# A change to a kernel

A Trainium2 kernel in raw Bass. Each change is traced through the code before it is run; then its result is given, and at the end why.

## The inputs

From the reference program:

~~~python
D_MODEL = 2048
BATCH = 1
SEQ = 256
DEPTH = 1
MIX_WIDTH = D_MODEL
MLA_WIDTH = D_MODEL // 2
HGRN_WIDTH = MIX_WIDTH - MLA_WIDTH
MLA_HEADS = 8
MLA_V_DIM = MLA_WIDTH // MLA_HEADS
MLA_NOPE_DIM = 128
MLA_ROPE_DIM = 64
MLA_Q_RANK = D_MODEL // 4
MLA_KV_RANK = D_MODEL // 8
ROPE_BASE = 10000.0
Q_BLOCK = 128
HGRN_HEADS = 8
HGRN_KEY_DIM = 128
HGRN_VAL_DIM = HGRN_WIDTH // HGRN_HEADS
HGRN_QK_WIDTH = HGRN_HEADS * HGRN_KEY_DIM
HGRN_CHUNK = 64
D_FF = 4 * D_MODEL
NORM_EPS = 1e-6
N_MOD = 6
IN_WIDTH = MLA_Q_RANK + MLA_KV_RANK + MLA_ROPE_DIM + 3 * HGRN_QK_WIDTH + 2 * HGRN_WIDTH
GRID_W = 64
WIN_R = 8
WIN_C = 16
ATTN_HEADS = 8
HEAD_DIM = 128
D_ATTN = ATTN_HEADS * HEAD_DIM
D_CONV = D_MODEL // 2
CONV_WIDTH = 31
CONV_PAD = CONV_WIDTH // 2
D_FF_2 = -(-8 * D_MODEL // (3 * 256)) * 256
EPS = 1e-6
IN_SPLITS = [D_ATTN, D_ATTN, D_ATTN, D_CONV, D_CONV, D_MODEL, D_MODEL]
N_IN = sum(IN_SPLITS)
_drawn_inputs = setup_inputs
def setup_inputs(seed=0):
    out = dict(first_inputs(seed))
    for name, value in second_inputs(seed + 1).items():
        if name != "x":
            out[name + "_2"] = value
    return out
def setup_inputs(seed=0):
    import zlib
    import numpy as np
    out = dict(_drawn_inputs(seed))
    spreads = {}
    factors = {'post_mix_g': 2.77,
     'pre_mlp_g': 2.831,
     'post_mlp_g': 2.819,
     'q_norm_g': 8.0,
     'kv_norm_g': 5.683,
     'hgrn_norm_g': 12.739,
     'hgrn_lb_logits_fwd': 3.093,
     'hgrn_lb_logits_bwd': 3.414,
     'rpb_2': 2.677,
     'conv_ln_b_2': 3.74,
     'b_dw_2': 2.782}
    for name, (base, spread) in spreads.items():
        noise = np.random.default_rng([zlib.crc32(name.encode()), seed]).standard_normal(out[name].shape)
        drawn = base * np.exp(spread * noise) if base else spread * noise
        out[name] = __import__('jax').numpy.asarray(drawn.astype(out[name].dtype))
    for name, factor in factors.items():
        out[name] = (out[name] * factor).astype(out[name].dtype)
    return out
~~~

## The kernel

This version passes the check below. Parts that the changes do not touch are left out, as marked.

~~~python
from contextlib import ExitStack
import numpy as np
import concourse.bass as bass
from concourse import mybir
F32 = mybir.dt.float32
F32R = mybir.dt.float32r
I32 = mybir.dt.int32
U8 = mybir.dt.uint8
ALU = mybir.AluOpType
ACT = mybir.ActivationFunctionType
AX = mybir.AxisListType
P = 128
T = 256
D = 2048
DT = D // P
HEADS = 8
KT = 4
CW = 256
NK = 2
NW = 512
SLOTS = 4
MW = 1024
SECTION_PIECES = 2 * DT
MOD_SLOTS = 4
EPS = 1e-6
Q_RANK, KV_RANK, ROPE = 512, 256, 64
# ... lines 27 to 75 left out
class Linear:
    def __init__(self, w, act, row_tile=0, row_tiles=DT, col0=0, width=CW, tiles=(0, P), out=None,
                 kind="plain", step=CW, tmp=None):
        self.w, self.act, self.row_tile, self.row_tiles = w, act, row_tile, row_tiles
        self.col0, self.width, self.tiles, self.out, self.kind = col0, width, tiles, out, kind
        self.step, self.tmp = step, tmp
        self.by_token = kind == "tokens"
        depth = NK if self.by_token else KT
        self.chunks = [(k, min(depth, row_tiles - k)) for k in range(0, row_tiles, depth)]
class Side:
    def __init__(self, rows, section, pieces):
        self.rows, self.section, self.pieces, self.width = rows, section, pieces, MW // rows
class Phase:
    def __init__(self, name, iters, body, side=None):
        self.name, self.iters, self.body, self.side = name, iters, body, side
        self.chunks = [(b, k0, kn) for b, (lin, _, _) in enumerate(body) for k0, kn in lin.chunks]
        self.n_chunks = len(self.chunks)
        self.n_panels = len(body)
        self.slot_uses = [sum(j % SLOTS == s for j in range(self.n_chunks)) for s in range(SLOTS)]
def plan_sides(phases):
    pieces = products = 0
    for ph in phases:
        if ph.side:
            ph.side.piece0, ph.side.product0 = pieces, products
            assert ph.side.rows * ph.iters == DT and pieces % MOD_SLOTS == 0
            pieces += ph.side.pieces * ph.iters
            products += ph.side.pieces * ph.side.rows * ph.iters
def plan(phases, uses):
    chunks, uses, panels, extras = 0, list(uses), 0, 0
    last = [None] * SLOTS
    for ph in phases:
        ph.chunk0, ph.use0, ph.panel0, ph.extra0 = chunks, list(uses), panels, extras
        ph.last_before = list(last)
        for s in range(SLOTS):
            uses[s] += ph.slot_uses[s] * ph.iters
        ph.n_extra = sum(EXTRA[lin.kind] for lin, _, _ in ph.body)
        extras += ph.n_extra * ph.iters
        assert ph.iters == 1 or ph.n_panels % 2 == 0
        panels += ph.n_panels * ph.iters
        for j in range(ph.n_chunks):
            last[j % SLOTS] = chunks + (ph.iters - 1) * ph.n_chunks + j
        chunks += ph.n_chunks * ph.iters
    return phases
def build(nc, d, out):
    ctx = ExitStack()
    with ctx:
# ... lines 122 to 131 left out
        def sem(name):
            return ctx.enter_context(nc.semaphore(name))
        w_raw = place("w_raw", [P, SLOTS, KT, CW], F32)
        w_hi = place("w_hi", [P, SLOTS, KT, CW], F32R)
        w_lo = place("w_lo", [P, SLOTS, KT, CW], F32R)
        wide = [t[:].rearrange("p s k n -> p s (k n)").rearrange("p s (k n) -> p s k n", n=NW)
                for t in (w_raw, w_hi, w_lo)]
# ... lines 139 to 159 left out
        ps = ctx.enter_context(nc.psum_tensor("ps", [P, 8, 512], F32))
# ... lines 161 to 165 left out
        w_mod_slots = w_raw[:].rearrange("p s k n -> p s (k n)")
# ... lines 167 to 218 left out
            return Linear(*a, **k)
        in_h = lin(w_in, acts, col0=832, out=proj[:, 7:47, :])
        in_m = lin(w_in, acts, out=proj[:, 0:6, :])
        in_r = lin(w_in, acts, col0=704, width=P, tiles=(0,), out=proj[:, 6:7, :])
        uq = lin(d["w_uq"][0], lat, row_tiles=4, width=192, step=192, tiles=(0, ROPE),
                 out=q1[:].rearrange("p h two t -> p (h two) t"))
        ukv = lin(d["w_ukv"][0], lat[:, 4:6], row_tiles=2,
                  out=kv1[:].rearrange("p h two t -> p (h two) t"))
        w_o = lin(d["w_out"][0], acts, out=y1)
        up = [lin(d["w_up"][0], acts, col0=h * D_FF // 2, out=ff1, kind="relu2", tmp=tmp1 if h else tmp_up)
              for h in range(2)]
        down = [lin(d["w_down"][0], ff1, row_tile=h * ff_half, row_tiles=ff_half, out=ym1,
                    kind="add" if h else "plain", tmp=tmp1) for h in range(2)]
        in_2 = lin(d["w_in_2"][0], acts, out=pr2)
        att_o = lin(d["w_attn_o_2"][0], heads_2, row_tiles=8, out=gate2[:, 0:16, :], kind="gated", tmp=tmp2)
        conv_o = lin(d["w_conv_o_2"][0], acts[:, 8:16], row_tiles=8, out=gate2[:, 0:16, :],
                     kind="gated_add", tmp=tmp2)
        out_2 = lin(d["w_out_2"][0], acts, out=y2)
        gate_l = lin(d["w_gate_up_2"][0], acts, out=None, kind="gate", tmp=tmp3)
        up_l = lin(d["w_gate_up_2"][0], acts, col0=ug, out=ff2, kind="up", tmp=tmp3)
        down2 = lin(d["w_down_2"][0], ff2, row_tiles=D_FF2 // P, width=NW, step=NW, out=y_tok, kind="tokens")
        phases = plan([
            Phase("in_h", 8, [(in_h, 0, 2), (in_h, 1, 2)], Side(2, 2, 8)),
            Phase("in_m", 1, [(in_h, 16, 0), (in_h, 17, 0), (in_h, 18, 0), (in_h, 19, 0),
                              (in_m, 0, 0), (in_m, 1, 0), (in_m, 2, 0), (in_r, 0, 0)]),
            Phase("uq", 2, [(uq, i, 4) for i in range(4)]),
            Phase("ukv", 2, [(ukv, i, 4) for i in range(4)]),
            Phase("w_o", panels // 2, [(w_o, 0, 2), (w_o, 1, 2)], Side(4, 4, 8)),
            Phase("up_0", 8, [(up[0], 0, 2), (up[0], 1, 2)], Side(2, 5, 4)),
            Phase("down_0", panels // 2, [(down[0], 0, 2), (down[0], 1, 2)]),
            Phase("up_1", 8, [(up[1], 0, 2), (up[1], 1, 2)]),
            Phase("down_1", panels // 2, [(down[1], 0, 2), (down[1], 1, 2)]),
            Phase("in_c", 4, [(in_2, 12, 2), (in_2, 13, 2)]),
            Phase("in_qk", 4, [(in_2, 0, 2), (in_2, 1, 2)]),
            Phase("in_v", 1, [(in_2, 8 + i, 0) for i in range(4)]),
            Phase("in_g", 1, [(in_2, 20 + i, 0) for i in range(16)]),
            Phase("att_o", 1, [(att_o, i, 0) for i in range(panels)]),
            Phase("conv_o", panels // 2, [(conv_o, 0, 2), (conv_o, 1, 2)]),
            Phase("out_2", panels // 2, [(out_2, 0, 2), (out_2, 1, 2)]),
            Phase("gate_up", D_FF2 // CW, [(gate_l, 0, 1), (up_l, 0, 1)]),
            Phase("down_2", 1, [(down2, i, 0) for i in range(D // NW)]),
        ], uses=[DT] * SLOTS)
        plan_sides(phases)
# ... lines 262 to 268 stand in the diff
        mod_products = sem("mod_products")
        mod_landed = [sem(f"mod_landed{s}") for s in range(MOD_SLOTS)]
        side_products = sem("side_products")
        mod_mm = sem("mod_mm")
        mods_done = sem("mods_done")
        extra = sem("extra")
        sigmoid_ready = sem("sigmoid_ready")
        def chunk_seq(ph, it, j):
            return ph.chunk0 + it * ph.n_chunks + j
        def freed(ph, it, j, first):
            if j >= SLOTS:
                return chunk_seq(ph, it, j - SLOTS) + 1
            if first:
# ... lines 282 to 287 stand in the diff
            return ph.side.piece0 + it * ph.side.pieces + i
        def side_all(name):
            s = by_name[name].side
            return s.product0 + s.rows * s.pieces * by_name[name].iters
        def pieces_at(ph, j):
            every = ph.n_chunks // ph.side.pieces if ph.side else 1
            return [j // every] if ph.side and j % every == every - 1 else []
        def extra_seq(ph, it, b):
            return ph.extra0 + it * ph.n_extra + sum(EXTRA[x.kind] for x, _, _ in ph.body[:b])
        def bank_pair(ph, b):
            return (ph.panel0 + b) % 2
        def summed_all(name):
            ph = by_name[name]
            return ph.panel0 + ph.n_panels * ph.iters
        def extra_all(name):
            ph = by_name[name]
            return ph.extra0 + ph.n_extra * ph.iters
        def column(name, i=0, n=1):
            return cols[:, COLUMN[name] + i:COLUMN[name] + i + n]
        class Count:
            def __init__(self, sem_, base=0):
                self.sem, self.base = sem_, base
            def __call__(self, n):
                return self.sem, self.base + n
        UNITS = 2 * HEADS
        ATT_STEPS = UNITS + 3
        shared = {}
        def count(name, steps):
            if name not in shared:
                shared[name] = [sem(name), 0]
            c = Count(*shared[name])
            shared[name][1] += steps
            return c
        class Norm:
            def __init__(self, src, tiles, dim, bank=5):
                self.src, self.tiles, self.dim, self.bank = src, tiles, dim, bank
                self.squared = count("norm_squared", tiles)
                self.added = count("norm_added", tiles)
                self.stat = count("norm_stat", 3)
        class Apply:
            def __init__(self, src, tiles, gain, dst, shift=None):
                self.src, self.tiles, self.gain, self.dst, self.shift = src, tiles, gain, dst, shift
                self.scaled = count("apply_scaled", tiles)
# ... lines 331 to 383 left out
        out_norm = {"w_o": n_y1, "down_1": n_m1, "out_2": n_y2}
        def panel_written(ph, it, b):
            if ph.body[b][0].kind == "add":
# ... lines 387 to 397 left out
        diag_mm, diag_moved = map(sem, ("diag_mm", "diag_moved"))
        ho_stat, ln_stat = Count(sem("ho_stat")), Count(sem("ln_stat"))
        hv_turned, hv_moved = Count(sem("hv_turned")), Count(sem("hv_moved"))
        level_mm, level_selected, level_updated, off_mm, off_moved = map(
            sem, ("level_mm", "level_selected", "level_updated", "off_mm", "off_moved"))
        ho_mm, ho_moved, ho_sq, ho_sum, hg_sig, hg_gate, h_out, h_hi, h_lo = map(
            sem, ("ho_mm", "ho_moved", "ho_sq", "ho_sum", "hg_sig", "hg_gate", "h_out", "h_hi", "h_lo"))
        pos_landed, angles, sines, rot_mm, rot_done = map(
            sem, ("pos_landed", "angles", "sines", "rot_mm", "rot_done"))
        bias_landed, bias_mm, bias_done, cb_sig, z_done, conv_step = map(
            sem, ("bias_landed", "bias_mm", "bias_done", "cb_sig", "z_done", "conv_step"))
        ln_mm, ln_mean, ln_center, ln_sq, ln_norm, ln_bias, ln_sig, gates_sig = map(
            sem, ("ln_mm", "ln_mean", "ln_center", "ln_sq", "ln_norm", "ln_bias", "ln_sig",
                  "gates_sig"))
        x_tok_turned, x_tok_moved, g_row_landed, panel_squared, half_weighed = map(
            sem, ("x_tok_turned", "x_tok_moved", "g_row_landed", "panel_squared", "half_weighed"))
        sq_sum, sq_root, sq_inv, out_ready, out_stored = map(
            sem, ("sq_sum", "sq_root", "sq_inv", "out_ready", "out_stored"))
        bias_rows = bias[:].rearrange("p s h i c -> p (s h i c)").rearrange("p (n w) -> p n w", w=512)
        block = ctx.enter_context(nc.Block())
        @block.sync
        def _(sp):
            sp.dma_start(consts[:, :], d["consts"]).then_inc(loads, 16)
            for dst, src in vector_loads(d, v_rows, early=True):
                sp.dma_start(dst, src).then_inc(loads, 16)
            def mod_piece(section, pair, s):
                rows = bass.ds(pair * (2 * P) + (s // 2) * P, P)
                col = section * D + (s % 2) * MW
                sp.dma_start(w_mod_slots[:, s, :], w_mod[rows, col:col + MW]).then_inc(landed[s], 16)
            for section in range(2):
                for s in range(SLOTS):
                    if section:
                        sp.wait_ge(mod_products, SECTION_PIECES - SLOTS + s + 1)
                    mod_piece(section, 0, s)
                if section == 0:
                    for half in range(2):
                        sp.dma_start(x_nat[:, half, :], d["x"][0, half * P:(half + 1) * P, :]).then_inc(x_loads, 16)
                with sp.Fori(1, DT // 2) as pair:
                    for s in range(SLOTS):
                        sp.wait_ge(mod_products, pair * SLOTS + (section * SECTION_PIECES - SLOTS + s + 1))
                        mod_piece(section, pair, s)
            def chunk(ph, it, j, first):
                b, k0, kn = ph.chunks[j]
# ... lines 441 to 447 stand in the diff
                panel = p0 + it * stride
                src = lin_.w[row:row + kn * P, bass.ds(panel * lin_.step + lin_.col0, lin_.width)]
                slot = j % SLOTS
                to = wide[0][:, slot, 0:kn, :] if lin_.by_token else w_raw[:, slot, 0:kn, 0:lin_.width]
                sp.dma_start(to, src.rearrange("(k p) n -> p k n", p=P)).then_inc(landed[slot], 16)
            def side(ph, it, i, first):
                s = ph.side
                n = piece_seq(ph, it, i)
                if not (first and n < MOD_SLOTS):
                    before = s.product0 + (it * s.pieces + (i + 1 - MOD_SLOTS)) * s.rows
                    if first and i < MOD_SLOTS:
                        before = s.product0
                    sp.wait_ge(side_products, before)
                col = s.section * D + i * s.width
                src = w_mod[bass.ds(it * (s.rows * P), s.rows * P), col:col + s.width]
                sp.dma_start(mod_w[:, i % MOD_SLOTS, :].rearrange("p (k n) -> p k n", k=s.rows),
                             src.rearrange("(k p) n -> p k n", p=P)).then_inc(mod_landed[i % MOD_SLOTS], 16)
            for ph in phases:
                if ph.name == "w_o":
                    sp.wait_ge(h_lo, 1)
                for j in range(ph.n_chunks):
                    chunk(ph, 0, j, True)
                    for i in pieces_at(ph, j):
                        side(ph, 0, i, True)
                if ph.iters > 1:
                    with sp.Fori(1, ph.iters) as it:
                        for j in range(ph.n_chunks):
                            chunk(ph, it, j, False)
                            for i in pieces_at(ph, j):
                                side(ph, it, i, False)
            for g in range(8):
                half, quarter = divmod(g, 4)
                cut = slice(quarter * NW, (quarter + 1) * NW)
                sp.wait_ge(out_ready, g + 1)
                sp.dma_start(out[0, half * P:(half + 1) * P, cut], y_tok[:, half, cut]).then_inc(out_stored, 16)
            sp.wait_ge(out_stored, 8 * 16)
        @block.gpsimd
        def _(pool):
# ... lines 486 to 494 stand in the diff
                    src = bass.AP(d["rpb_2"].tensor,
                                  (i - r + WIN_R - 1) * RPB_W + WIN_C - 1 - (GRID_W - 1),
# ... lines 497 to 502 stand in the diff
        def _(pe):
            def panel(ph, it, b, first, opens=False):
                lin_ = ph.body[b][0]
                seq, pair = panel_seq(ph, it, b), bank_pair(ph, b)
                if not (first and ph.panel0 + b < 2):
                    pe.wait_ge(summed, seq - 1)
                ids = chunk_ids(ph, b)
# ... lines 510 to 516 stand in the diff
                        kk = k0 + k
                        at_first, at_last = j == ids[0] and k == 0, j == ids[-1] and k == kn - 1
                        for n, c in enumerate(lin_.tiles):
                            hi = w_hi[:, slot, k, c:c + P]
                            lo = w_lo[:, slot, k, c:c + P]
                            bank = 2 * pair + n
                            pe.matmul(ps[:, bank, :], hi, lin_.act[:, kk, :, :], start=at_first,
                                      stop=False, skip_group_check=True)
                            mm = pe.matmul(ps[:, bank, 0:T], lo, lin_.act[:, kk, 0, :], start=False,
                                           stop=at_last, skip_group_check=True)
                    mm.then_inc(chunk_used, 1)
                    beside(ph, j)
                if ph.name in out_norm and not first:
                    n = out_norm[ph.name]
                    for i in range(2):
                        done = (it * 2 + (b - 2)) * 2 + i
                        pe.wait_ge(*n.squared(done + 1))
                        pe.matmul(ps[:, 5, 0:T], ones[:, :], ring[:, 2 * b + i, :], stop=False,
                                  start=opens and b == i == 0,
                                  skip_group_check=True).then_inc(n.added.sem, 1)
            def token_panel(ph, b):
                lin_ = ph.body[b][0]
                seq, pair = panel_seq(ph, 0, b), bank_pair(ph, b)
                pe.wait_ge(summed, seq - 1)
                if b >= 2:
                    pe.wait_ge(panel_squared, 2 * (b - 1))
                ids = chunk_ids(ph, b)
# ... lines 544 to 550 stand in the diff
                        at_first, at_last = j == ids[0] and k == 0, j == ids[-1] and k == kn - 1
                        hi, lo = wide[1][:, slot, k, :], wide[2][:, slot, k, :]
                        for half in range(2):
                            o = ps[:, 2 * pair + half, :]
                            a_hi, a_lo = (lin_.act[:, k0 + k, i, half * P:(half + 1) * P] for i in range(2))
                            pe.matmul(o, a_hi, hi, start=at_first, stop=False)
                            pe.matmul(o, a_hi, lo, start=False, stop=False)
                            mm = pe.matmul(o, a_lo, hi, start=False, stop=at_last)
                    mm.then_inc(chunk_used, 1)
                    beside(ph, j)
            def turn_residual(g):
                half, quarter = divmod(g, 4)
                if g >= 4:
                    pe.wait_ge(x_tok_moved, g - 3)
                for i in range(4):
                    mm = pe.transpose(ps[:, 4 + g % 4, i * P:(i + 1) * P],
                                      x_res[:, 4 * quarter + i, half * P:(half + 1) * P], ident)
                mm.then_inc(x_tok_turned, 1)
            def relu_tiles(name):
                return lambda k: (extra, by_name[name].extra0 + 3 * (k // 2))
            ready = {
                "in_h": a_x1.lo, "up_0": a_x2.lo, "in_c": a_x3.lo, "gate_up": a_x4.lo,
                "w_o": lambda k: att1.lo(min(k, HEADS)), "att_o": att2.lo,
                "conv_o": lambda k: s_conv.lo(k // 2), "out_2": lambda k: s_merged.lo(k // 2),
                "down_0": relu_tiles("up_0"), "down_1": relu_tiles("up_1"),
                "down_2": lambda k: (extra, by_name["gate_up"].extra0 + 4 * (k // 2)),
            }
            def norm(n, first=0):
                for k in range(first, n.tiles):
                    pe.wait_ge(*n.squared(k + 1))
                    pe.matmul(ps[:, n.bank, 0:T], ones[:, :], ring[:, k % 4, :], start=k == 0,
                              stop=k == n.tiles - 1, skip_group_check=first > 0).then_inc(n.added.sem, 1)
            def turn_values(tiles, done):
                for i in range(2 * HEADS):
                    half, h = divmod(i, HEADS)
                    pe.transpose(ps[:, 4 + i // 4, (i % 4) * P:(i % 4 + 1) * P],
                                 tiles[:, h, half * P:(half + 1) * P], ident).then_inc(done.sem, 1)
            def attention_step(a, scores, u):
                def pv(h):
                    pe.wait_ge(*a.moved(2 * h + 2))
                    if h >= 1:
                        pe.wait_ge(*a.lo(h))
                    for s in range(2):
# ... lines 594 to 619 left out
            def beside(ph, j):
                if ph.name == "in_m" and j % 2 == 1 and j < 2 * N_STEPS - 1:
                    level_step((j + 1) // 2)
                if ph.name == "in_v" and j % 2 == 1 and j < 13:
                    bias_step((j + 3) // 2)
                if ph.name == "in_g" and j % 3 == 2 and (j + 1) // 3 < ATT_STEPS:
                    attention_step(att2, scores_2, (j + 1) // 3)
                if ph.name == "down_2" and j >= 24 and j % 2 == 0 and (j - 24) // 2 < 8:
                    turn_residual((j - 24) // 2)
                if ph.name == "att_o" and 1 <= j <= 4:
# ... lines 630 to 665 left out
            def hgrn_start():
# ... lines 667 to 669 left out
                for h in range(HEADS):
                    for half in range(2):
                        i = 2 * h + half
                        cut = slice(half * P, (half + 1) * P)
                        pe.matmul(ps[:, 4 + i // 4, (i % 4) * P:(i % 4 + 1) * P], qb[:, h, cut],
                                  hq[:, h, cut], start=True, stop=True).then_inc(diag_mm, 1)
# ... lines 676 to 721 left out
            def before_in_m():
                pe.wait_ge(summed, summed_all("in_h"))
                pe.wait_ge(side_products, side_all("in_h"))
# ... lines 725 to 728 left out
            def before_uq():
                pe.wait_ge(summed, summed_all("in_m"))
# ... lines 731 to 733 left out
            def before_w_o():
                pe.wait_ge(summed, summed_all("ukv"))
                pe.wait_ge(h_lo, 1)
                for first_, tiles, n in ((0, proj[ROPE:P, 6:7, :], 1), (1, q1, 4)):
                    for i in range(n):
                        rhs = proj[ROPE:P, 6, :] if n == 1 else q1[ROPE:P, 2 * i:2 * i + 2, 1, :]
                        width = T if n == 1 else 2 * T
                        if n == 4 and i == 0:
                            pe.wait_ge(rot_done, 3)
                        pe.matmul(ps[ROPE:P, i, 0:width], consts[ROPE:P, C_RT:C_RT + ROPE], rhs,
                                  start=True, stop=True).then_inc(rot_mm, 1)
                turn_values(att1.v, att1.v_turned)
                def scores(h, half, o):
                    q_ = slice(half * P, (half + 1) * P)
# ... lines 748 to 753 left out
            def before_up_0():
                pe.wait_ge(summed, summed_all("w_o"))
                norm(n_y1, DT - 4)
                pe.wait_ge(side_products, side_all("w_o"))
                sum_mods(mod_acc, 2)
                norm(n_x2)
            def before_down_0():
                pe.wait_ge(side_products, side_all("up_0"))
                sum_mods(mod_acc, 2)
            def before_in_c():
                pe.wait_ge(extra, extra_all("down_1"))
# ... lines 765 to 770 left out
            def before_in_g():
                pe.wait_ge(summed, summed_all("in_v"))
# ... lines 773 to 782 left out
            def before_gate_up():
                pe.wait_ge(summed, summed_all("out_2"))
                norm(n_y2, DT - 4)
                norm(n_x4)
            hooks = {
                "uq": before_uq, "w_o": before_w_o, "up_0": before_up_0, "down_0": before_down_0,
                "in_c": before_in_c, "in_m": before_in_m,
                "in_v": before_in_v, "in_g": before_in_g, "att_o": before_att_o,
                "gate_up": before_gate_up,
            }
            start()
            for ph in phases:
                hooks.get(ph.name, lambda: None)()
                for b in range(len(ph.body)):
                    if ph.body[b][0].by_token:
# ... lines 798 to 801 left out
                if ph.name in out_norm:
                    looped = 2
                    for b in range(len(ph.body)):
                        panel(ph, 1, b, False, opens=True)
                if ph.iters > 1:
                    with pe.Fori(looped, ph.iters) as it:
                        for b in range(len(ph.body)):
                            panel(ph, it, b, False)
        @block.scalar
        def _(act):
            def split(ph, it, b, first, ids):
                lin_ = ph.body[b][0]
                for j in ids:
                    kn, slot = ph.chunks[j][2], j % SLOTS
                    uses = ph.use0[slot] + it * ph.slot_uses[slot] + j // SLOTS + 1
                    act.wait_ge(landed[slot], uses * 16)
                    free = freed(ph, it, j, first)
                    if free is not None:
                        act.wait_ge(chunk_used, free)
                    if lin_.by_token:
                        act.copy(wide[1][:, slot, 0:kn, :], wide[0][:, slot, 0:kn, :]).then_inc(hi_ready, 1)
                    else:
                        act.copy(w_hi[:, slot, 0:kn, 0:lin_.width],
                                 w_raw[:, slot, 0:kn, 0:lin_.width]).then_inc(hi_ready, 1)
                    if not (first and b == 0):
                        beside(ph, it, j, first)
            def evict(ph, it, b, first):
                lin_ = ph.body[b][0]
                seq = panel_seq(ph, it, b)
                act.wait_ge(chunk_used, chunk_seq(ph, it, chunk_ids(ph, b)[-1]) + 1)
                if lin_.by_token:
# ... lines 833 to 843 left out
                pair, n = bank_pair(ph, b), len(lin_.tiles)
# ... lines 845 to 847 left out
                if lin_.kind == "gate":
# ... lines 849 to 851 left out
                    act.activation(gate3[:, :, :], lin_.tmp[:, pair, :, :], ACT.Sigmoid).then_inc(sigmoid_ready, 1)
# ... lines 853 to 911 left out
            def beside(ph, it, j, first):
                if ph.name == "in_g" and j % 3 == 2 and (j - 2) // 3 < ATT_STEPS:
                    attention_step(att2, (j - 2) // 3)
                if ph.name == "down_2" and j >= 28 and j % 2 == 0 and (j - 28) // 2 < 8:
# ... lines 916 to 920 left out
                if ph.name == "att_o":
# ... lines 922 to 967 left out
            def hgrn_end():
# ... lines 969 to 981 left out
                for i in range(4):
                    cut = slice(i * 512, (i + 1) * 512)
                    act.wait_ge(ho_mm, 2 * i + 2)
                    act.copy(flat[:, cut], ps[:, 4 + i, :]).then_inc(ho_moved, 1)
                    act.wait_ge(ho_moved, i + 1)
                    act.activation(squared[:, cut], flat[:, cut], ACT.Square).then_inc(ho_sq, 1)
# ... lines 988 to 991 left out
            def before_in_m():
                act.wait_ge(summed, summed_all("in_h"))
                hgrn_start()
            def before_uq():
                act.wait_ge(summed, summed_all("in_m"))
# ... lines 997 to 1004 left out
            def before_up_0():
                act.wait_ge(summed, summed_all("w_o"))
                norm(n_y1, first=DT - 2)
                norm(n_x2, r_y1)
                apply(a_x2)
            def gate_z():
                act.wait_ge(summed, summed_all("in_c"))
                act.activation(cb, cb, ACT.Sigmoid).then_inc(cb_sig, 1)
            def before_in_c():
                act.wait_ge(extra, extra_all("down_1"))
                norm(n_m1, first=DT - 2)
                norm(n_x3, r_m1)
                apply(a_x3)
            def before_att_o():
                act.wait_ge(summed, summed_all("in_g"))
                act.activation(gate2[:, 0:DT, :], gate2[:, 0:DT, :], ACT.Sigmoid).then_inc(gates_sig, 1)
            def before_in_g():
                move_values(att2.v_tok[:], att2.v_turned, att2.v_moved)
            def before_conv_o():
                act.wait_ge(ln_norm, HEADS + 1)
                split_tiles(s_conv)
            def before_out_2():
                act.wait_ge(extra, extra_all("conv_o"))
                split_tiles(s_merged)
            def before_gate_up():
                act.wait_ge(summed, summed_all("out_2"))
                norm(n_y2, first=DT - 2)
                norm(n_x4, r_y2)
                apply(a_x4)
            hooks = {"in_h": before_in_h, "in_m": before_in_m, "uq": before_uq, "ukv": before_ukv, "w_o": before_w_o,
                     "up_0": before_up_0, "in_c": before_in_c,
                     "in_qk": gate_z, "in_g": before_in_g, "att_o": before_att_o,
                     "conv_o": before_conv_o, "out_2": before_out_2, "gate_up": before_gate_up}
            start()
            follow_stream(act, phases, split, evict, hooks, beside)
            act.wait_ge(sq_sum, 2)
            act.activation(stat[:, :], stat[:, :], ACT.Sqrt).then_inc(sq_root, 1)
        @block.vector
        def _(dve):
            count = [0]
            def link(ins):
                ins.then_inc(dve_chain, 1)
                count[0] += 1
                dve.wait_ge(dve_chain, count[0])
            def split(ph, it, b, first, ids):
# ... lines 1050 to 1060 stand in the diff
                for i in pieces_at(ph, j):
                    modulation(ph, it, i, first)
                if ph.name == "in_m" and j % 2 == 1 and 3 <= j < 2 * N_STEPS + 3:
                    level_step((j - 3) // 2)
                if ph.name == "in_v" and j % 2 == 1:
                    bias_step((j - 1) // 2)
                if ph.name == "in_g" and j % 3 == 2 and (j - 2) // 3 < ATT_STEPS:
                    attention_step(att2, (j - 2) // 3)
                if ph.name == "att_o":
                    layer_norm_step(j)
                if ph.name in ("in_qk", "in_v", "in_g"):
                    round_ = ("in_qk", "in_v", "in_g").index(ph.name)
                    taps, before = ROUND_TAPS[round_], sum(ROUND_TAPS[:round_])
                    tiles = HEADS // ph.iters
                    steps = tiles * taps
                    for n in range(j * steps // ph.n_chunks, (j + 1) * steps // ph.n_chunks):
                        i, tap = divmod(n, taps)
                        convolution(it * tiles + i, before + tap, it * steps + (HEADS * before + n))
            def modulation(ph, it, i, first):
                s = ph.side
                slot = i % MOD_SLOTS
                uses = (s.piece0 + i) // MOD_SLOTS + it * (s.pieces // MOD_SLOTS) + 1
                dve.wait_ge(mod_landed[slot], uses * 16)
                acc = mod_acc[:].rearrange("p a b -> p (a b)")[:, i * s.width:(i + 1) * s.width]
                done = s.product0 + (it * s.pieces + i) * s.rows
                for k in range(s.rows):
                    w = mod_w[:, slot, k * s.width:(k + 1) * s.width]
                    c = silu_c[:, bass.ds(it * s.rows + (DT + k), 1)]
                    if first and k == 0:
                        ins = dve.tensor_scalar(acc, w, c, None, ALU.mult)
                    else:
                        dve.wait_ge(side_products, done + k)
                        ins = dve.scalar_tensor_tensor(acc, w, c, acc, ALU.mult, ALU.add)
                    ins.then_inc(side_products, 1)
            def convolution(tile, n, done):
                tap = (PAD, *range(PAD), *range(PAD + 1, TAPS))[n]
                shift = tap - PAD
                to, end = max(0, -shift), min(T, T - shift)
                w = cols[:, bass.ds(tile + (COLUMN["w_dw_2"] + tap * HEADS), 1)]
                z_ = z[:, bass.ds(tile, 1), to + shift:end + shift]
                o = zc[:, bass.ds(tile, 1), to:end]
                if n == 0:
                    ins = dve.tensor_scalar(o, z_, w, cols[:, bass.ds(tile + COLUMN["b_dw_2"], 1)],
# ... lines 1104 to 1108 left out
            def evict(ph, it, b, first):
                lin_, p0, stride = ph.body[b]
                seq = panel_seq(ph, it, b)
                pair, n = bank_pair(ph, b), len(lin_.tiles)
# ... lines 1113 to 1115 left out
                if lin_.by_token:
                    weigh_by_gain(ph, b)
                    return
                high, low = ps[:, 2 * pair:2 * pair + n, 0:T], half_sum[:, pair, 0:n, :]
                dve.wait_ge(half_ready, seq + 1)
                if lin_.kind == "plain":
                    dve.tensor_tensor(lin_.out[:, tiles, :], high, low, ALU.add).then_inc(summed, 1)
                    return
                tmp = lin_.tmp[:, pair, :, :]
                dve.tensor_tensor(tmp, high, low, ALU.add).then_inc(summed, 1)
                dve.wait_ge(summed, seq + 1)
                if lin_.kind == "add":
                    o = lin_.out[:, tiles, :]
                    dve.tensor_tensor(o, o, tmp, ALU.add).then_inc(extra, 1)
                elif lin_.kind == "gated":
                    o = lin_.out[:, tiles, :]
                    dve.tensor_tensor(o, o, tmp, ALU.mult).then_inc(extra, 1)
                elif lin_.kind == "gated_add":
                    dve.tensor_tensor(tmp, tmp, gate2[:, bass.ds(tile0 + DT, n), :], ALU.mult).then_inc(extra, 1)
                    dve.wait_ge(extra, ex + 1)
                    o = lin_.out[:, tiles, :]
                    dve.tensor_tensor(o, o, tmp, ALU.add).then_inc(extra, 1)
                elif lin_.kind == "gate":
                    dve.wait_ge(sigmoid_ready, it + 1)
                    dve.tensor_tensor(gate3[:, :, :], gate3[:, :, :], tmp, ALU.mult).then_inc(extra, 1)
                else:
                    if lin_.kind == "relu2":
# ... lines 1143 to 1147 left out
                    hi = lin_.out[:, tiles, 0, :]
                    dve.tensor_scalar(hi, tmp, 1.0, None, ALU.mult).then_inc(extra, 1)
                    dve.wait_ge(extra, ex + 2)
                    dve.tensor_tensor(lin_.out[:, tiles, 1, :], tmp, hi.bitcast(F32), ALU.subtract).then_inc(extra, 1)
            def weigh_by_gain(ph, b):
                dve.wait_ge(chunk_used, chunk_seq(ph, 0, chunk_ids(ph, b)[-1]) + 1)
                dve.wait_ge(g_row_landed, 16)
                cut, bank = slice(b * NW, (b + 1) * NW), 2 * bank_pair(ph, b)
                dve.tensor_tensor(y_tok[:, 1, cut], ps[:, bank + 1, :], g_row[:, cut],
                                  ALU.mult).then_inc(half_weighed, 1)
                dve.wait_ge(panel_squared, 2 * b + 1)
                dve.tensor_tensor(y_tok[:, 0, cut], ps[:, bank, :], g_row[:, cut],
# ... lines 1160 to 1169 left out
            def apply(a):
                def low(k):
                    dve.wait_ge(*a.hi(k + 1))
                    hi = a.dst[:, k, 0, :].bitcast(F32)
                    if a.shift is None:
                        ins = dve.tensor_tensor(a.dst[:, k, 1, :], ring[:, k % 4, :], hi, ALU.subtract)
                    else:
                        tile, c0 = a.shift
                        ins = dve.scalar_tensor_tensor(a.dst[:, k, 1, :], ring[:, k % 4, :],
                                                       tile[:, c0 + k:c0 + k + 1], hi, ALU.add, ALU.subtract)
                    ins.then_inc(a.lo.sem, 1)
                for k in range(a.tiles + 2):
# ... lines 1182 to 1186 left out
                    if k >= 2:
                        low(k - 2)
                dve.wait_ge(*a.lo(a.tiles))
            def residual(r, gain):
                for j in range(4):
# ... lines 1192 to 1195 left out
                    cut = slice(4 * j, 4 * j + 4)
                    dve.tensor_tensor(x_res[:, cut, :], x_res[:, cut, :], r.src[:, cut, :],
# ... lines 1198 to 1205 left out
            def split_tiles(s):
                for n, k in enumerate(range(0, s.tiles, 2)):
                    dve.wait_ge(*s.hi(n + 1))
                    dve.tensor_tensor(s.dst[:, k:k + 2, 1, :], s.src[:, k:k + 2, :],
                                      s.dst[:, k:k + 2, 0, :].bitcast(F32), ALU.subtract).then_inc(s.lo.sem, 1)
            def attention_step(a, u):
# ... lines 1212 to 1236 left out
                if u >= 4 and u % 2 == 0 and (u - 4) // 2 < HEADS:
                    h = (u - 4) // 2
                    dve.wait_ge(*a.hi(h + 1))
                    dve.tensor_tensor(a.dst[:, h, 1, :], ps[:, 7, 0:T], a.dst[:, h, 0, :].bitcast(F32),
                                      ALU.subtract).then_inc(a.lo.sem, 1)
# ... lines 1242 to 1248 left out
            def layer_norm_step(j):
# ... lines 1250 to 1254 left out
                if 1 <= j <= 4:
                    for k in (2 * j - 2, 2 * j - 1):
                        dve.tensor_tensor(zc[:, k, :], zc[:, k, :], mean[:, :], ALU.subtract).then_inc(ln_center, 1)
# ... lines 1258 to 1282 left out
            def start():
# ... lines 1284 to 1288 left out
                for section in range(2):
                    done = section * SECTION_PIECES
                    landings = section * DT // 2
                    def piece(pair, s, first):
# ... lines 1293 to 1297 left out
                        else:
                            dve.wait_ge(mod_products, pair * SLOTS + (done + s - 1))
# ... lines 1300 to 1302 left out
                    for s in range(SLOTS):
                        piece(0, s, s < 2)
                    with dve.Fori(1, DT // 2) as pair:
                        for s in range(SLOTS):
# ... lines 1307 to 1314 left out
            def hgrn_start():
                for i, name in enumerate(("hgrn_lb_logits_fwd", "hgrn_lb_logits_bwd")):
                    dve.tensor_tensor(lb[:, 2 * i, :], column(name, 0, HEADS), column(name, HEADS, HEADS),
                                      ALU.subtract).then_inc(lb_diff, 1)
# ... lines 1319 to 1364 left out
            def hgrn_end():
# ... lines 1366 to 1389 left out
                dve.tensor_tensor(acts[:, HEADS:2 * HEADS, 1, :], qb[:, :, :],
                                  acts[:, HEADS:2 * HEADS, 0, :].bitcast(F32), ALU.subtract).then_inc(h_lo, 1)
                dve.wait_ge(h_lo, 1)
            def before_in_m():
                dve.wait_ge(summed, summed_all("in_h"))
                hgrn_start()
            def before_uq():
                dve.wait_ge(summed, summed_all("in_m"))
                hgrn_end()
            def rope_angles():
                r = slice(ROPE, P)
# ... lines 1401 to 1418 left out
            def before_w_o():
                r = slice(ROPE, P)
                dve.wait_ge(sines, 1)
                dve.wait_ge(summed, summed_all("ukv"))
# ... lines 1423 to 1441 left out
            def before_up_0():
                dve.wait_ge(summed, summed_all("w_o"))
# ... lines 1444 to 1450 left out
            def before_in_c():
                dve.wait_ge(extra, extra_all("down_1"))
# ... lines 1453 to 1461 left out
            def before_att_o():
                dve.wait_ge(summed, summed_all("in_g"))
# ... lines 1464 to 1468 left out
            def before_out_2():
                dve.wait_ge(extra, extra_all("conv_o"))
                split_tiles(s_merged)
            def before_gate_up():
                dve.wait_ge(summed, summed_all("out_2"))
# ... lines 1474 to 1477 left out
            hooks = {"in_h": before_in_h, "in_m": before_in_m, "uq": before_uq, "ukv": rope_angles, "w_o": before_w_o,
                     "up_0": before_up_0,
                     "down_0": lambda: take_mods(2, 10), "in_c": before_in_c, "in_qk": gate_z,
                     "att_o": before_att_o, "conv_o": before_conv_o, "out_2": before_out_2,
                     "gate_up": before_gate_up}
            start()
            follow_stream(dve, phases, split, evict, hooks, beside)
            dve.wait_ge(panel_squared, 2 * len(by_name["down_2"].body))
# ... lines 1486 to 1491 left out
            dve.wait_ge(summed, summed_all("down_2"))
            dve.wait_ge(x_tok_moved, 8)
            for g in range(8):
                half, quarter = divmod(g, 4)
                cut = slice(quarter * NW, (quarter + 1) * NW)
                y = y_tok[:, half, cut]
                dve.scalar_tensor_tensor(y, y, stat[:, half:half + 1], x_tok[:, half, cut],
                                         ALU.mult, ALU.add).then_inc(out_ready, 1)
def follow_stream(eng, phases, split, evict, hooks, beside):
    def run(ph, it, first, before):
        for b in range(len(ph.body)):
            ids = chunk_ids(ph, b)
            split(ph, it, b, first, ids[:SLOTS])
# ... lines 1505 to 1513 left out
            split(ph, it, b, first, ids[SLOTS:])
    before = None
    for ph in phases:
        last = len(ph.body) - 1
        run(ph, 0, True, before)
        if ph.iters > 1:
            with eng.Fori(1, ph.iters) as it:
                run(ph, it, False, (ph, it - 1, last, False))
        before = (ph, ph.iters - 1, last, ph.iters == 1)
    evict(*before)
def chunk_ids(ph, b):
    return [j for j, (bb, _, _) in enumerate(ph.chunks) if bb == b]
# ... lines 1526 to 1537 left out
N_EARLY_VECTORS = sum(COLUMN[n] < P for n, _ in VECTORS)
# ... lines 1539 to 1542 left out
def kernel(**inputs):
# ... lines 1544 to 1547 left out
    for name in INPUTS + [n for n, _ in VECTORS]:
# ... lines 1549 to 1556 left out
~~~

## The check

Each version is built for the chip and then run in the instruction-level simulator with its race detector on. The run must end, and the outputs must be finite and agree with the reference within bounds. A version can fail by a data race, a semaphore race, a deadlock, NaN or inf, wrong values, a read of memory that it has not written, or a refusal by the build. The simulator fills memory that was never written with NaN and refuses most reads of bytes that still belong to an earlier tile.

## Change 1, to the kernel above

~~~diff
--- before.py
+++ after.py
@@ -262,7 +262,7 @@
         by_name = {ph.name: ph for ph in phases}
         landed = [sem(f"landed{s}") for s in range(SLOTS)]
         hi_ready = sem("hi_ready")
-        lo_ready = sem("lo_ready")
+        lo_ready = [sem(f"lo_ready{s}") for s in range(SLOTS)]
         chunk_used = sem("chunk_used")
         half_ready = sem("half_ready")
         summed = sem("summed")
@@ -282,6 +282,8 @@
                 before = ph.last_before[j % SLOTS]
                 return None if before is None else before + 1
             return chunk_seq(ph, it - 1, max(i for i in range(ph.n_chunks) if i % SLOTS == j % SLOTS)) + 1
+        def lo_uses(ph, it, j):
+            return ph.use0[j % SLOTS] + it * ph.slot_uses[j % SLOTS] + (j // SLOTS + 1 - DT)
         def panel_seq(ph, it, b):
             return ph.panel0 + it * ph.n_panels + b
         def piece_seq(ph, it, i):
@@ -441,7 +443,7 @@
                 lin_, p0, stride = ph.body[b]
                 free = freed(ph, it, j, first)
                 if free is not None:
-                    sp.wait_ge(lo_ready, free)
+                    sp.wait_ge(lo_ready[j % SLOTS], lo_uses(ph, it, j) - 1)
                 else:
                     sp.wait_ge(mod_products, 2 * SECTION_PIECES - SLOTS + j + 1)
                 row = (lin_.row_tile + k0) * P
@@ -486,9 +488,28 @@
             pool.dma_start(masks_i[:, :], d["masks"]).then_inc(late_loads, 16)
             for dst, src in vector_loads(d, v_rows, early=False):
                 pool.dma_start(dst, src).then_inc(late_loads, 16)
+            def remainders(ph, it):
+                slot = SLOTS - 1
+                for j in range(slot, ph.n_chunks, SLOTS):
+                    b, _, kn = ph.chunks[j]
+                    lin_ = ph.body[b][0]
+                    cut = (slice(None), slot, slice(0, kn), slice(0, lin_.width))
+                    raw, high, low = wide if lin_.by_token else (w_raw, w_hi, w_lo)
+                    pool.wait_ge(hi_ready, chunk_seq(ph, it, j) + 1)
+                    pool.tensor_tensor(low[cut], raw[cut], high[cut].bitcast(F32),
+                                       ALU.subtract).then_inc(lo_ready[slot], 1)
+            def remainders_of(names):
+                for ph in phases:
+                    if ph.name in names:
+                        remainders(ph, 0)
+                        if ph.iters > 1:
+                            with pool.Fori(1, ph.iters) as it:
+                                remainders(ph, it)
+            remainders_of(("in_h", "in_m"))
             pool.wait_ge(h_lo, 1)
             pool.dma_start(pos_i[ROPE:P, :],
                            d["positions"][0:1, :].to_broadcast([ROPE, T])).then_inc(pos_landed, 16)
+            remainders_of(("uq", "ukv", "w_o", "up_0", "down_0", "up_1", "down_1"))
             pool.wait_ge(*r_m1.added(4))
             for r in range(GRID_ROWS):
                 for i in range(GRID_ROWS):
@@ -497,6 +518,7 @@
                                   [[1, GRID_W], [RPB_H * RPB_W, HEADS], [1, GRID_W]])
                     rows = slice((r % 2) * GRID_W, (r % 2 + 1) * GRID_W)
                     pool.dma_start(bias[rows, r // 2, :, i, :], src).then_inc(bias_landed, 16)
+            remainders_of(("in_c", "in_qk", "in_v", "in_g", "att_o", "conv_o", "out_2", "gate_up", "down_2"))
             pool.wait_ge(extra, extra_all("gate_up"))
             pool.dma_start(g_row[:, :], d["ffn_post_g_2"][0:1, :].to_broadcast([P, D])).then_inc(g_row_landed, 16)
         @block.tensor
@@ -510,7 +532,7 @@
                 for j in ids:
                     _, k0, kn = ph.chunks[j]
                     slot = j % SLOTS
-                    pe.wait_ge(lo_ready, chunk_seq(ph, it, j) + 1)
+                    pe.wait_ge(lo_ready[slot], lo_uses(ph, it, j))
                     if first and b == 0 and ph.name in ready:
                         pe.wait_ge(*ready[ph.name](k0 + kn))
                     for k in range(kn):
@@ -544,7 +566,7 @@
                 for j in ids:
                     _, k0, kn = ph.chunks[j]
                     slot = j % SLOTS
-                    pe.wait_ge(lo_ready, chunk_seq(ph, 0, j) + 1)
+                    pe.wait_ge(lo_ready[slot], lo_uses(ph, 0, j))
                     if b == 0 and ph.name in ready:
                         pe.wait_ge(*ready[ph.name](k0 + kn))
                     for k in range(kn):
@@ -1050,11 +1072,12 @@
                 lin_ = ph.body[b][0]
                 for j in ids:
                     kn, slot = ph.chunks[j][2], j % SLOTS
-                    dve.wait_ge(hi_ready, chunk_seq(ph, it, j) + 1)
-                    cut = (slice(None), slot, slice(0, kn), slice(0, lin_.width))
-                    raw, high, low = wide if lin_.by_token else (w_raw, w_hi, w_lo)
-                    dve.tensor_tensor(low[cut], raw[cut], high[cut].bitcast(F32),
-                                      ALU.subtract).then_inc(lo_ready, 1)
+                    if slot < SLOTS - 1:
+                        dve.wait_ge(hi_ready, chunk_seq(ph, it, j) + 1)
+                        cut = (slice(None), slot, slice(0, kn), slice(0, lin_.width))
+                        raw, high, low = wide if lin_.by_token else (w_raw, w_hi, w_lo)
+                        dve.tensor_tensor(low[cut], raw[cut], high[cut].bitcast(F32),
+                                          ALU.subtract).then_inc(lo_ready[slot], 1)
                     if not (first and b == 0):
                         beside(ph, it, j, first)
             def beside(ph, it, j, first):
~~~

### Trace

1. Hunks in order.
 - `lo_ready` becomes four semaphores, one per weight slot.
 - New `lo_uses(ph, it, j)`: the per-slot count of a chunk's remainder.
 - SP `chunk`: the wait before refilling `w_raw[:, slot]` becomes `lo_ready[j % SLOTS]` at `lo_uses - 1`.
 - GpSimd: new `remainders` / `remainders_of` compute `w_lo` slot 3 (or `wide[2]` slot 3) for three groups of phases. These are placed before `wait_ge(h_lo, 1)`, before `wait_ge(*r_m1.added(4))` and before `wait_ge(extra, extra_all("gate_up"))`.
 - PE `panel` and `token_panel`: wait on `lo_ready[slot]` at `lo_uses`.
 - DVE `split`: subtracts only for slots 0 to 2; `beside` still runs for every j.

2. Counts. `plan(..., uses=[DT] * SLOTS)` starts `use0` at 16 per slot. In `in_h` there are 2 panels of 4 chunks, so 8 chunks and 2 uses per slot per trip.
 - it=0, j=0: 16+0+0+1-16 = 1. j=7, slot 3: 16+0+1+1-16 = 2.
 - it=3, j=3: 16+6+0+1-16 = 7, which is the seventh slot-3 remainder.
 - it=7, j=7: 16+14+1+1-16 = 16 = 8 trips × 2.

 SP for it=0, j=7 waits for 1, which is the remainder of j=3. The counts agree.

3. Do phase boundaries keep slot and count together? Chunks per trip are 8 (`in_h`), 32 (`in_m`), 4 (`uq`, one chunk per panel), 4 (`ukv`), 16 (`att_o`), 4 (`conv_o`), 8 (`gate_up`). For `down_2`, `D_FF_2` = 22·256 = 5632, so there are 44 row tiles, 22 chunks per panel at NK = 2, and 88 chunks. `use0` advances by `slot_uses * iters` in every case, so the count follows the slot whatever the phase length.

4. Can two engines increment one semaphore? DVE increments `lo_ready[slot]` under `if slot < SLOTS - 1`, and GpSimd increments only `lo_ready[3]`. Each semaphore has one producer in program order, and SP and PE wait with values of that slot alone.

5. Buffer hazards of slot 3.
 - RAW: GpSimd waits `hi_ready >= chunk_seq + 1`. ACT increments that in chunk order after reading `landed[slot]`, so raw and high are both present.
 - WAR on `w_lo` slot 3: ACT waited `chunk_used >= freed` before writing high, so the previous matmuls on that slot are finished before GpSimd starts.
 - WAR on `w_raw`: SP waits for the GpSimd increment, which fires at completion on all eight cores as the Trainium skill's GPSIMD page describes.

 Each core works on its own partitions, and no GpSimd instruction here reads another one's output.

6. Operand legality. `pool.tensor_tensor` has three SBUF operands: F32, an F32 bitcast and F32R output, the same shapes DVE used. The PSUM prohibition for GpSimd is not touched. Sharing the port pair with DVE costs time only. `wide` is a list of three and unpacks like the tuple.

7. GpSimd now executes in a single stream, so its old waits can delay the remainders behind them, and the remainders can delay its old DMAs. Three junctions need testing.

8. Junction `h_lo`. Does `h_lo` need a slot-3 remainder of `uq`? `in_h` and `in_m` remainders come before the wait, and `h_lo` comes from DVE `hgrn_end`, called in `before_uq`. The first `split` of `uq` covers only j=0, since panel 0 holds one chunk; slot 3 is j=3, in panel 3. PE `before_uq` waits on `summed_all("in_m")`, which GpSimd has already served. SP's `h_lo` wait stands only at `w_o`. The `pos_landed` DMA is issued before any `uq` remainder. No cycle appears in the printed lines.

9. Junction `r_m1.added(4)`. `in_c` panel 0 holds j=0..3, so slot 3 of `in_c` waits until GpSimd passes this point. The residual belongs to the work that precedes `in_c`'s matmuls: DVE `before_in_c` waits `extra_all("down_1")`, whose remainders GpSimd has done. PE meets `in_c` j=3 only after its own `before_in_c`. DVE skips j=3 without waiting, and ACT's rounding of j=0..3 waits on `chunk_used` of `down_1`. No cycle is visible here either.

10. Junction `g_row`. The order on GpSimd is now `remainders_of((... "gate_up", "down_2"))`, then `pool.wait_ge(extra, extra_all("gate_up"))`, then `pool.dma_start(g_row...).then_inc(g_row_landed, 16)`. Before the change the DMA was issued once `gate_up` was over. Now it comes after all 22 slot-3 remainders of `down_2`: j = 3, 7, ..., 83, 87. Who needs `g_row` earlier? DVE `weigh_by_gain(ph, b)`: `dve.wait_ge(g_row_landed, 16)`, already for b=0.

11. By hand. Panel 0 is j=0..21. GpSimd serves j=3, 7, 11, 15, 19; DVE serves the others; PE finishes panel 0. Panel 1 is j=22..43. `follow_stream` splits `ids[:SLOTS]`, j=22..25, with `split(ids[SLOTS:])` last. The nine lines between are left out, so the exact place of `evict` cannot be read there.

12. Does the conclusion depend on those lines? PE `token_panel` supplies an independent constraint: at b=2, `if b >= 2: pe.wait_ge(panel_squared, 2 * (b - 1))` requires `panel_squared >= 2`, and `pe.wait_ge(summed, seq - 1)` requires panel 0's sum. Within `weigh_by_gain(0)`, the `g_row_landed` wait precedes the multiplies that write both halves of `y_tok`; DVE also waits `panel_squared >= 1` there after `half_weighed`. Panel 0's eviction, and so PE panel 2, stands behind `g_row_landed`.

13. The return edge. GpSimd needs `hi_ready` for chunk 87, in panel 3 (j=66..87). ACT `split` for j=87 waits `chunk_used >= chunk_seq(83) + 1`, so PE must have used j=83, also in panel 3, after panel 2 in PE's program order. The cycle is: the `g_row` DMA waits on GpSimd's j=87; that on ACT's j=87; that on PE panel 3; that on PE panel 2; that on panel 0's weighing; that on `g_row_landed`.

14. Could `g_row_landed` be raised elsewhere? The only printed increment is this DMA, and the diff leaves it single. Four slots cannot absorb the distance either: from panel 0's end, 66 more chunks must pass. The semaphore stays at 0 on every schedule.

15. Weighing. Slot counts, producers and buffer reuse close with `lo_uses`, `slot < SLOTS - 1` and the `chunk_used` wait; the first two junctions show no cycle. The third closes a cycle that depends on no timing: DVE stops in `weigh_by_gain(0)` of `down_2`, and PE, ACT, SP and GpSimd then run dry. No earlier race or wrong value was found. The forecast is a deadlock in the last phase.

Verdict before the run: it deadlocks (chance of passing: 3 in 100).

### Result

The version deadlocked.

~~~text
DeadlockException: Deadlock detected!
simulate(): machine quiescent with 66 timeline(s) still parked — deadlock:
  core 0 I-10530: parked on SemWait { wait: SyncWait { sync_type: semaphore, id: 107, ant_name: Some("lo_ready2"), wait_mode: sem_ge_imm, wait_value: Some(203), wait_reg: None }, receive_overhead_ns: 29 }
  core 0 I-10
~~~

## Trying a fix

Step 13 found the cycle. With `panels` likely 8, `lo_ready2` at 203 is `down_2` j=26, the first slot-2 remainder behind panel 0's eviction; the message is cut before `g_row_landed`. The `g_row` DMA must precede `down_2`'s remainders; the other two DMA groups already precede their users.

~~~diff
--- before.py
+++ after.py
@@ -519,7 +519,8 @@
                     rows = slice((r % 2) * GRID_W, (r % 2 + 1) * GRID_W)
                     pool.dma_start(bias[rows, r // 2, :, i, :], src).then_inc(bias_landed, 16)
-            remainders_of(("in_c", "in_qk", "in_v", "in_g", "att_o", "conv_o", "out_2", "gate_up", "down_2"))
+            remainders_of(("in_c", "in_qk", "in_v", "in_g", "att_o", "conv_o", "out_2", "gate_up"))
             pool.wait_ge(extra, extra_all("gate_up"))
             pool.dma_start(g_row[:, :], d["ffn_post_g_2"][0:1, :].to_broadcast([P, D])).then_inc(g_row_landed, 16)
+            remainders_of(("down_2",))
         @block.tensor
         def _(pe):
~~~

The DMA now waits only for `gate_up`, whose slot-3 remainders GpSimd has finished, so `g_row_landed` no longer depends on `down_2`'s slot-3 remainders. The new wait holds back j=3 until `gate_up`'s last eviction; DVE skips j=3, so that eviction should not need it. Counts and producers stay the same, and the run had already reached `down_2`. What remains is a fault in the left-out tail or in `follow_stream`'s hidden lines, which is unlikely. Chance of passing: 93 in 100.

The patched version passed the check.

The pass confirms that the `g_row` DMA's place was the fault; the patch, not run on a chip, cures it. It gives up the overlap of early `down_2` slot-3 remainders with `gate_up`'s last eviction. The try's "must precede `down_2`'s remainders" is too strong: those of j=3 to 23 could likely stay ahead of the DMA. That j=26 comes first behind panel 0's eviction was a guess at left-out lines of `follow_stream`, and the bound j=23 rests on the same lines.

## Why change 1 failed

The rule comes from the code: a later instruction on one stream cannot pass an earlier unmet wait, so a DMA placed behind work that waits for it is never issued. Before the change GpSimd had no remainders ahead of the `g_row` DMA, and that protected these lines. A chip would hang too; the Trainium skill's page on debugging hangs lists unsatisfiable semaphore waits as a usual cause.

The trace in hindsight. Steps 10 to 13 decided it, with step 10 finding the moved DMA. Recounted, their numbers hold: 88 chunks, 22 slot-3 remainders, 66 chunks after panel 0, and panel 3 as j=66 to 87. Step 13 closes the cycle through panel 2 and chunk 87, a true constraint, but the machine likely stopped earlier, in panel 1. With `panels` taken as 8, that answers step 11's open doubt: panel 0's eviction likely comes after j=25 and before j=26. Step 12 leaned on left-out lines for what raises `panel_squared` and `summed`. Steps 8 and 9 also rested partly on left-out hooks; the patched version keeps both junctions and passed, so neither deadlocks in the simulator.

To carry over. When streamed work is moved onto an engine whose queue also issues DMAs, check for each DMA or other instruction now placed behind that work whether the work, directly or through other engines, needs a step that waits for it.
